# A change to a kernel

A Trainium2 kernel in Tile. Each change is traced through the code before it is run; then its result is given, and at the end why.

## The inputs

From the reference program:

~~~python
D_MODEL = 1024
BATCH = 1
SEQ = 256
DEPTH = 1
SB_HEADS = 8
SB_HEAD_DIM = 64
SB_WIDTH = SB_HEADS * SB_HEAD_DIM
SB_BLOCK = 128
GLA_HEADS = 4
GLA_DK = 64
GLA_DV = 128
GLA_KW = GLA_HEADS * GLA_DK
GLA_VW = GLA_HEADS * GLA_DV
GLA_RANK = 16
GLA_TAU = 16.0
GLA_CHUNK = 64
D_FF = 2816
CONV_WIDTH = 3
EPS = 1e-6
IN_SIZES = (SB_WIDTH, SB_WIDTH, SB_WIDTH,
            GLA_KW, GLA_KW, GLA_VW, GLA_VW,
            GLA_RANK,
            D_MODEL, D_MODEL)
IN_TOTAL = sum(IN_SIZES)
D_POOL = D_MODEL // 2
POOL_WINDOWS = (2, 4, 8, 16)
N_POOL_GROUPS = len(POOL_WINDOWS)
POOL_GROUP_DIM = D_POOL // N_POOL_GROUPS
V_HEAD_DIM = 64
N_HEADS = (D_MODEL // 2) // V_HEAD_DIM
D_ATTN = N_HEADS * V_HEAD_DIM
D_MIX = D_POOL + D_ATTN
QK_NOPE_DIM = 64
QK_ROPE_DIM = 32
QK_DIM = QK_NOPE_DIM + QK_ROPE_DIM
Q_LORA_RANK = D_MODEL // 4
KV_LORA_RANK = D_MODEL // 8
ROPE_THETA = 10000.0
Q_BLOCK = 128
D_IN_PROJ = D_POOL + Q_LORA_RANK + KV_LORA_RANK + QK_ROPE_DIM
N_EXPERTS = 32
def setup_inputs(seed=0):
    out = dict(first_inputs(seed))
    for name, value in second_inputs(seed + 1).items():
        if name != "x":
            out[name + "_2"] = value
    return out
def setup_inputs(seed=0):
    import zlib
    import numpy as np
    out = dict(_drawn_inputs(seed))
    spreads = {}
    factors = {'b_gate': 2.955, 'conv_b': 3.005, 'b_gate_up_2': 8.0, 'b_down_2': 8.0, 'b_router_2': 3.091}
    for name, (base, spread) in spreads.items():
        noise = np.random.default_rng([zlib.crc32(name.encode()), seed]).standard_normal(out[name].shape)
        drawn = base * np.exp(spread * noise) if base else spread * noise
        out[name] = __import__('jax').numpy.asarray(drawn.astype(out[name].dtype))
    for name, factor in factors.items():
        out[name] = (out[name] * factor).astype(out[name].dtype)
    return out
~~~

## The kernel

This version passes the check below. Parts that the changes do not touch are left out, as marked.

~~~python
from contextlib import ExitStack
import numpy as np
import concourse.bass as bass
import concourse.tile as tile
from concourse import mybir
F32 = mybir.dt.float32
F32R = mybir.dt.float32r
BF16 = mybir.dt.bfloat16
I32 = mybir.dt.int32
U32 = mybir.dt.uint32
AF = mybir.ActivationFunctionType
OP = mybir.AluOpType
AX = mybir.AxisListType
PSUM = bass.MemoryType.PSUM
PE = mybir.EngineType.PE
P = 128
T = 256
D = 1024
DC = 8
NF = 22
NE = 32
CAP = 64
EPS = 1e-6
NEG = -1.0e30
RING_A = 3
RING_B = 2
RING_X = 2
RING_C = 4
RING = RING_A + RING_B + RING_X + RING_C
EARLY = 3
QSCALE = 96.0 ** -0.5
ALPHA = 1.702
LIMIT = 7.0
VEC = {}
# ... lines 35 to 40 left out
NVEC = _n
CST = {}
# ... lines 43 to 47 left out
NCST = _n
# ... lines 49 to 60 left out
TWO_PI = 6.283185307179586
MAGIC = 12582912.0
PI_LO = 3.1415925
TWO_PI_PARTS = (6.28125, 0.0019350051879882812, 3.0199159795074593e-07)
W_IN_ORDER = (("gqk", 1536), ("gv", 2048), ("sbq", 0), ("sbk", 512), ("sbv", 1024), ("gr", 2560),
# ... lines 66 to 69 left out
    def put(name, v):
        (a, b), m = (CST[name], c) if name in CST else (CS1[name], c1)
        m[:, a:b] = v
    put("suf", np.where(i[:, None] >= i[None, :], -1.0, 0.0))
    same = (i[:, None] // 64) == (i[None, :] // 64)
# ... lines 75 to 99 left out
def layout(inp):
# ... lines 101 to 136 left out
    o["wo2"] = kp(a["w_out_2"][0])
    o["gf2"] = np.concatenate([col(a["g_ffn_norm_2"]), col(a["g_final_2"])], 1)
    o["wr"] = kp(a["w_router_2"][0])
    o["br"] = a["b_router_2"]
    wgu = a["w_gate_up_2"][0].reshape(NE, 2, 4, P, 2, D)
    wdn = a["w_down_2"][0].reshape(NE, 1, 2, 4, P, D)
    o["wexp"] = np.concatenate([wgu.transpose(0, 4, 1, 3, 2, 5).reshape(NE, 4, P, 4096),
                                wdn.transpose(0, 1, 2, 4, 3, 5).reshape(NE, 2, P, 4096)], 1)
    o["wexp"][NE - 1, 4:6] = wdn[NE - 1, 0].reshape(2, 4, P, 2, 512).transpose(3, 2, 0, 1, 4).reshape(2, P, 4096)
    o["bgu"] = a["b_gate_up_2"][0].reshape(NE, 4, 512).transpose(1, 0, 2).reshape(P, 512)
    o["bdn"] = a["b_down_2"][0]
    return {k: np.ascontiguousarray(v) for k, v in o.items()}
def build(nc, tc, a, out, dump=lambda name, ap: None, upto=99):
    ctx = ExitStack()
    mm = nc.tensor.matmul
# ... lines 152 to 155 left out
    with ctx:
        enter = ctx.enter_context
        enter(tc.manual_schedule(engines={PE, mybir.EngineType.SP}))
        cp = enter(tc.tile_pool(name="cp", bufs=1))
        ring = [enter(tc.tile_pool(name="ra", bufs=RING_A))] * RING_A
        rx = enter(tc.tile_pool(name="rx", bufs=RING_X))
        aux = enter(tc.tile_pool(name="aux", bufs=4, space=PSUM))
        front = ExitStack()
        fenter = front.enter_context
        mmp = fenter(tc.tile_pool(name="mm", bufs=4, space=PSUM))
        hls = [fenter(tc.tile_pool(name="hl", side="right", bufs=2))] * 2
        fc = fenter(tc.tile_pool(name="fc", side="right", bufs=1))
        rs = fenter(tc.tile_pool(name="rs", side="right", bufs=1))
        phase = ExitStack()
        ctx.push(phase)
        def table(name, after=None):
            phase.close()
            with tc.issue_after(after.ins) if after else ExitStack():
                pre = tc.keep_in_program_order(nc.scalar.preload_act_table_set(name))
            phase.enter_context(tc.issue_after(pre.ins if hasattr(pre, "ins") else pre))
        LNEXP = "natural_log_exp_and_others"
        table(LNEXP)
        def load(pool, name, shape, ap, rows=P):
            t = pool.tile(shape, F32, name=name)
            nc.sync.dma_start(out=t if rows == P else t[0:rows, :], in_=ap)
            return t
        def ring_tile():
            ring.append(ring.pop(0))
            return ring[-1].tile([P, 4096], F32, name="w")
        def wload(ap, n=4096):
            t = ring_tile()
            nc.sync.dma_start(out=t[:, :n], in_=ap)
            return t
        def eload(i):
            t = ring_tile()
            cuts = (0, 4096) if i < 6 * NE - 4 else (0, 2048, 4096) if i < 6 * NE - 1 else (0, 2048, 3072, 4096)
            for p, q in zip(cuts, cuts[1:]):
                nc.sync.dma_start(out=t[:, p:q], in_=a["wexp"][i // 6, i % 6, :, p:q])
            return t
        def bank(pool, name):
            return pool.tile([P, 512], F32, name=name)
        xs = ExitStack()
        hl0 = hls[0]
        hls.append(xs.enter_context(tc.tile_pool(name="hx", side="right", bufs=1)))
        def hl_tiles(shape, name=""):
            hls.append(hls.pop(0))
            return [hls[-1].tile(shape, F32R, name=name + n) for n in ("hi", "lo")]
        xhl = rx.tile([P, 4096], F32, name="w")
        halves = [xhl[:, i * 2048:(i + 1) * 2048].rearrange("p (k t) -> p k t", k=DC).bitcast(F32R) for i in range(2)]
        xsq = rx.tile([P, 4096], F32, name="w")
        xT, sq = (xsq[:, i * 2048:(i + 1) * 2048].rearrange("p (k t) -> p k t", k=DC) for i in range(2))
        vecs = load(fc, "vecs", [P, NVEC], a["vecs"])
        for c in range(2):
            nc.sync.dma_start(out=xT[:, 4 * c:4 * c + 4, :], in_=a["xT"][:, 4 * c:4 * c + 4, :])
        w0 = ring_tile()
        for p, q in ((0, 128), (128, 256), (256, 512)):
            nc.sync.dma_start(out=w0[:].rearrange("p (k n) -> p k n", k=DC)[:, :, p:q], in_=a["win"][0, :, :, p:q])
        cst2 = load(cp, "cst2", [P, NCS2], a["cst2"])
        gf2 = load(cp, "gf2", [P, 2 * DC], a["gf2"])
        cst1 = load(fc, "cst1", [P, NCS1], a["cst1"])
        def vec(name, j=0, n=1):
            s = VEC[name][0]
            return vecs[:, s + j:s + j + n]
        def const(name):
            (s, e), t = (CST[name], cst) if name in CST else (CS1[name], cst1)
            return t[:, s:e]
        def const2(name):
            s, e = CS2[name]
            return cst2[:, s:e]
        ident = const2("ident")
        ones = cp.tile([P, P], F32, name="ones")
        nc.vector.memset(ones, 1.0)
        def rstd(ps, n, name, y=None):
            u = rs.tile([P, T], F32, name="rs_u")
            l = rs.tile([P, T], F32, name="rs_l")
            if y is None:
                y = rs.tile([P, T], F32, name=name)
# ... lines 233 to 240 left out
        def split(src, n, name=""):
            hi, lo = hl_tiles([P, n], name)
            act(hi, src, AF.Copy)
            vtt(lo, src, hi[:].bitcast(F32), op=OP.subtract)
            return hi, lo
        def split3(src, k, n):
            hi, lo = hl_tiles([P, 1024])
            hv = hi[:].rearrange("p (k n) -> p k n", k=k)
            lv = lo[:].rearrange("p (k n) -> p k n", k=k)
            act(hv, src, AF.Copy)
            vtt(lv, src, hv.bitcast(F32), op=OP.subtract)
            return hv, lv
        def unit_b(ps, hv, lv, xh, xl, nk, k0=0, k1=None, start=True):
            ks = range(k0, nk if k1 is None else k1)
            for k in ks:
                mm(ps, hv[:, k, :], xh[:, k, :], start=start and k == 0, stop=False, skip_group_check=True)
                mm(ps, hv[:, k, :], xl[:, k, :], start=False, stop=False, skip_group_check=True)
            for k in ks:
                mm(ps, lv[:, k, :], xh[:, k, :], start=False, stop=k == nk - 1, skip_group_check=True)
# ... lines 260 to 300 left out
        def run(gen):
            for _ in gen:
                pass
        def fill(gens, n):
            for _ in range(n):
                while gens:
                    try:
                        next(gens[0])
                        break
                    except StopIteration:
                        gens.pop(0)
        def colsum(sq, nk, ps, start=True, stop=True):
            for k in range(nk):
                mm(ps, ones, sq[:, k, :], start=start and k == 0, stop=stop and k == nk - 1, skip_group_check=True)
# ... lines 315 to 323 left out
        ap1 = ats.enter_context(tc.tile_pool(name="ap1", side="right", bufs=1))
        tp = ats.enter_context(tc.tile_pool(name="tp", side="right", bufs=2))
        cst = load(ap1, "cst", [P, NCST], a["cst"])
        nones = ap1.tile([P, P], F32, name="nones")
# ... lines 328 to 331 left out
        def s2():
            return ap1.tile([P, 512], F32, name="s2", bufs=3)
        wt = {}
        for j, (name, _) in enumerate(W_IN_ORDER):
            wt[name] = (lambda j=j: wload(a["win"][j].rearrange("p k n -> p (k n)")))
        gqk = ap1.tile([P, 4, T], F32, name="gqk")
        gq, gk = gqk[:, 0:2, :], gqk[:, 2:4, :]
        vv = ap1.tile([P, 4, 512], F32, name="vv")
        gv, sbv = vv[:, 0:2, :], vv[:, 2:4, :]
        qk = ap1.tile([P, 8, T], F32, name="qk")
        sbq, sbk = qk[:, 0:4, :], qk[:, 4:8, :]
        gr = ap1.tile([P, 4, T], F32, name="gr")
        gates = ap1.tile([P, 16, T], F32, name="gates")
        r0 = rs.tile([P, T], F32, name="r")
        rcol = fc.tile([P, 2], F32, name="rcol")
        r0b = r0[:].unsqueeze(1).to_broadcast([P, 2, T])
        def ev_cols(dst, scale=None):
            def f(j, ps):
                o, i = dst[:, 2 * j:2 * j + 2, :], ps[:].rearrange("p (a t) -> p a t", a=2)
                if scale is None:
                    vtt(o, i, r0b, op=OP.mult)
                else:
                    stt(o, i, scale, r0b, op0=OP.mult, op1=OP.mult)
            return f
        def ev_gqk(j, ps):
            ev_cols((gq, gk)[j], (0.125, None)[j])(0, ps)
        def ev_rows(dst):
            def f(tt, ps):
                act(dst[:, tt, :], ps, AF.Copy, scale=rcol[:, tt:tt + 1])
            return f
        def later(f):
            yield from f()
# ... lines 364 to 371 left out
        wgs = tuple(ap1.tile([P, DC, 16], F32R, name=n) for n in ("wgh", "wgl"))
# ... lines 373 to 376 left out
        gaT = ap1.tile([16, T], F32, name="gaT")
        vtt(gaT, gaps[:16, :T], r0[0:16, :], op=OP.mult)
        rps = bank(aux, "aux")
        for tt in range(2):
# ... lines 381 to 395 left out
        for tt in range(2):
# ... lines 397 to 400 left out
        ls = ap1.tile([P, 2, 256], F32, name="ls")
# ... lines 402 to 412 left out
        cums = ap1.tile([P, 2, 4, 64], F32, name="ls")
# ... lines 414 to 416 left out
        qdki = ap1.tile([P, 4, T], F32, name="qdki")
        qd, ki = qdki[:, 0:2, :], qdki[:, 2:4, :]
        ke = ap1.tile([P, 2, T], F32, name="ke")
        fl = lambda t: (t if isinstance(t, bass.AP) else t[:]).rearrange("p k t -> p (k t)")
        dec = ap1.tile([P, 2, 4], F32, name="dec")
# ... lines 422 to 433 left out
        gm = ap1.tile([P, 1, 128], I32, name="gm")
        nc.vector.tensor_copy(gm[:, 0, :], const("glamask"))
        attT = ap1.tile([P, 2, 4, 128], F32, name="attT")
        nc.gpsimd.memset(attT, 0.0)
        kps = bank(aux, "aux")
        for tt in range(2):
# ... lines 440 to 450 left out
        ket = ap1.tile([P, 2, 2, 128], F32, name="ls")
# ... lines 452 to 467 left out
        S = ap1.tile([P, 3, 2, 128], F32, name="S")
# ... lines 469 to 474 left out
        og = [bank(aux, "aux") for _ in range(2)]
# ... lines 476 to 487 left out
        og_s = ap1.tile([P, 2, 2, T], F32, name="gqk")
        gsq = ap1.tile([P, 2, 512], F32, name="attT")
# ... lines 490 to 497 left out
        gl = ap1.tile([P, 2, 512], F32, name="qdki")
# ... lines 499 to 504 left out
        bmask = ap1.tile([P, 128], BF16, name="bmask")
        nc.vector.tensor_copy(bmask, const("sbmask"))
        bid = fc.tile([P, 128], BF16, name="bid")
        nc.vector.tensor_copy(bid, ident)
        sh = ap1.tile([P, 4, T], F32R, name="sh")
        sl = ap1.tile([P, 4, T], F32R, name="sl")
        fill(fillers, 5)
        def sb_z(h):
# ... lines 513 to 520 left out
            l = tp.tile([P, 512], F32, name="t1")[:, :384]
            sp = tp.tile([P, 512], F32, name="t2")[:, :384]
# ... lines 523 to 527 left out
        def sb_c(z, sp):
            suf = const("suf")
            mm(z[:, 0:256], suf, sp[:, 0:256], start=False, stop=False, skip_group_check=True)
            mm(z[:, 128:256], nones, sp[:, 256:384], start=False, stop=False, skip_group_check=True)
            mm(z[:, 256:384], suf, sp[:, 256:384], start=False, stop=True, skip_group_check=True)
            w = tp.tile([P, 512], F32, name="t3")[:, :384]
            act(w, z[:, :384], AF.Exp)
            return w
        def sb_o(h, w, ops):
            o = ops[(h % 2) * 64:(h % 2) * 64 + 64, 0:256]
            mm(o, sbv[:, 0, h * 64:(h + 1) * 64], w[:, 0:256], start=True, stop=False, skip_group_check=True)
            mm(o[:, 128:256], sbv[:, 1, h * 64:(h + 1) * 64], w[:, 256:384], start=False, stop=True,
               skip_group_check=True)
        def sb():
            for p in range(4):
                zz = [sb_z(2 * p + i) for i in range(2)]
                yield
                ww = [sb_c(*v) for v in zz]
                yield
                o = bank(mmp, "mm")
                for i in range(2):
                    sb_o(2 * p + i, ww[i], o)
                act(sh[:, p, :], o[:, :T], AF.Copy)
                vtt(sl[:, p, :], o[:, :T], sh[:, p, :].bitcast(F32), op=OP.subtract)
                yield
# ... lines 553 to 557 left out
        for i, _ in enumerate(sb()):
# ... lines 559 to 563 left out
        posi = ap1.tile([P, T], I32, name="posi")
        nc.gpsimd.dma_start(out=posi, in_=a["pos"].to_broadcast([P, T]))
        rope = const("rope")
        cs = fc.tile([P, T], F32, name="cs")
# ... lines 568 to 582 left out
        bg2 = fc.tile([P, 16], F32, name="bg2")
# ... lines 584 to 598 left out
        yh = ap1.tile([P, DC, T], F32R, name="vv")
        yl = ap1.tile([P, DC, T], F32R, name="qk")
        wv = [w[:].rearrange("p (k n) -> p k n", k=4) for w in wb]
        for c2 in range(4):
# ... lines 603 to 610 left out
            ya = tp.tile([P, 512], F32, name="t1")
            yb = tp.tile([P, 512], F32, name="t2")
# ... lines 613 to 624 left out
        def ev_out(t0):
            def f(j, ps):
# ... lines 627 to 631 left out
                q = tp.tile([P, 2, T], F32, name="t3")
# ... lines 633 to 642 left out
        def ffn_split(w, i):
            v = w[:].rearrange("p (k n) -> p k n", k=DC)
            return zip(*[split3(v[:, :, (2 * i + s) * 128:(2 * i + s + 1) * 128], DC, 128) for s in range(2)])
# ... lines 646 to 652 left out
        ring.extend([enter(tc.tile_pool(name="rb", side="left", bufs=RING_B))] * RING_B)
        tp = xs.enter_context(tc.tile_pool(name="fp", side="right", bufs=2))
        table("gelu_apprx_tanh_and_others")
        acc = [bank(aux, "aux") for _ in range(4)]
        apad = [tp.tile([P, T + 2], F32, name="apad%d" % i, bufs=1) for i in range(2)]
# ... lines 658 to 660 left out
        def ffn_pair(j, hv, lv):
# ... lines 662 to 666 left out
            g = tp.tile([P, T], F32, name="ffg")
            vtt(g, ps[:, T:2 * T], rf, op=OP.mult)
            b = tp.tile([P, T], F32, name="ffb")
# ... lines 670 to 674 left out
            hi = tp.tile([P, T], F32R, name="ffh", bufs=4)
            lo = tp.tile([P, T], F32R, name="ffl", bufs=4)
# ... lines 677 to 679 left out
        def ffn_out(k, hv, lv, cs=range(8), first=False, last=False):
            hi, lo = actq[k]
            for c in cs:
                o = acc[c // 2][:, (c % 2) * T:(c % 2 + 1) * T]
                w1 = hv[:, c * 128:(c + 1) * 128]
                w2 = lv[:, c * 128:(c + 1) * 128]
                mm(o, w1, hi, start=first and c % 2 == 0, stop=False, skip_group_check=True)
                mm(o, w1, lo, start=False, stop=False, skip_group_check=True)
                mm(o, w2, hi, start=False, stop=last, skip_group_check=True)
# ... lines 689 to 713 left out
        bX = enter(tc.tile_pool(name="bX", side="left", bufs=1))
        bx = ExitStack()
        b2x = bx.enter_context(tc.tile_pool(name="b2x", side="left", bufs=1))
        X = bX.tile([P, DC, T], F32, name="X")
        vh = b2x.tile([P, DC, T], F32R, name="vh")
        vl = b2x.tile([P, DC, T], F32R, name="vl")
        gfa = fc.tile([P, DC], F32, name="gfa")
# ... lines 721 to 729 left out
        for c2 in range(4):
            q = tp.tile([P, 2, 2, T], F32, name="nsq", bufs=2)
# ... lines 732 to 735 left out
            for i in range(2):
                q_ = tp.tile([P, T], F32, name=("ffh", "ffl")[i], bufs=4)
                vtt(q_, q[:, i, 0, :], q[:, i, 1, :], op=OP.add)
                sums.append(q_)
        y12 = b2x.tile([P, 2, T], F32, name="y12")
        r1, r12 = y12[:, 0, :], y12[:, 1, :]
        r12b = r12.unsqueeze(1).to_broadcast([P, 2, T])
        def norms():
# ... lines 744 to 747 left out
            u12 = tp.tile([P, 2, T], F32, name="u12", bufs=1)
            l12 = tp.tile([P, 2, T], F32, name="l12", bufs=1)
# ... lines 750 to 762 left out
        def ev_qkv(j, ps):
            if j == 0:
                vtt(qkv["qkl"][:, 0:2, :], ps[:].rearrange("p (a t) -> p a t", a=2), r12b, op=OP.mult)
            else:
                vtt(qkv["qkl"][:, 2, :], ps[:, 0:T], r12, op=OP.mult)
                vtt(qkv["kr"], ps[0:64, T:2 * T], r12[0:64, :], op=OP.mult)
# ... lines 769 to 775 left out
        b2 = front.enter_context(tc.tile_pool(name="b2", side="right", bufs=1))
        b3x = ExitStack()
        b3 = b3x.enter_context(tc.tile_pool(name="b3", side="right", bufs=1))
# ... lines 779 to 784 left out
        wexp = [eload(i) for i in range(RING - RING_C - 2)]
        qkl = qkv["qkl"] = b3.tile([P, 3, T], F32, name="qkl")
        krd = b3.tile([P, T], F32, name="kr")
        kr = qkv["kr"] = krd[0:64, :]
        run(head)
        upad = b2.tile([P, 4, T + 16], F32, name="pa")
        nc.gpsimd.memset(upad[:, :, 0:16], 0.0)
        def ev_u(j, ps):
            vtt(upad[:, 2 * j:2 * j + 2, 16:], ps[:].rearrange("p (a t) -> p a t", a=2), r12b, op=OP.mult)
        ufill = [tile_b(w2s[1], DC, vh, vl, ev_u)]
        fill(ufill, 2)
        q2 = b3.tile([P, 3, T], F32, name="diff")
# ... lines 797 to 800 left out
        ra = rb = b3.tile([P, 2, T], F32, name="pt")
# ... lines 802 to 815 left out
        ps = bank(mmp, "mm")
# ... lines 817 to 819 left out
        q4 = b2x.tile([P, 8, T], F32, name="vh")
        k4 = b2x.tile([P, 8, T], F32, name="vl")
        for i in range(2):
            nc.vector.tensor_copy(k4[64:128, 4 * i:4 * i + 4, :], krd[64:128, :].unsqueeze(1).to_broadcast([64, 4, T]))
        V = b3.tile([P, 2, 512], F32, name="V")
# ... lines 825 to 842 left out
        for tt in range(2):
# ... lines 844 to 846 left out
        sA = b2.tile([P, 4, T + 16], F32, name="pb")
        sB = b3.tile([P, 4, T + 16], F32, name="pc")
        W = T + 16
# ... lines 850 to 854 left out
        tmp = b3.tile([P, 4, 16], F32, name="ptmp")
        diff = b3.tile([P, 4, T], F32, name="diff")
        yp = b3.tile([P, 4, T], F32, name="pc")
# ... lines 858 to 863 left out
        q3 = b2.tile([P, 4, T], F32, name="pb")
        mh = b2.tile([P, DC, T], F32R, name="wq")
        ml = [b2.tile([P, 4, T], F32R, name=n) for n in ("wkv", "pa")]
# ... lines 867 to 888 left out
        bmla = b3.tile([P, 128], BF16, name="bmla")
        nc.vector.tensor_copy(bmla, const("mlamask"))
        prt = {}
        def mla_s(h):
# ... lines 893 to 897 left out
            mx = b3.tile([P, 2], F32, name="mx", bufs=3)
# ... lines 899 to 901 left out
            if h % 2 == 0:
                prt[0] = b3.tile([P, 2, 384], F32, name=("qkl", "diff")[(h // 2) % 2])
            pr = prt[0][:, h % 2, :]
            sm = b3.tile([P, 2], F32, name="sm", bufs=3)
# ... lines 906 to 911 left out
        def mla_t(h, pr):
            ps = bank(mmp, "mm")
            for i in range(3):
                nc.tensor.transpose(ps[:, i * 128:(i + 1) * 128], pr[:, i * 128:(i + 1) * 128], ident)
            pt = b3.tile([P, 384], F32, name=("pt", "wpool")[h % 2])
            nc.scalar.copy(pt, ps[:, 0:384])
            return pt
        def mla_o(p, pts):
            ops = bank(mmp, "mm")
            for st_ in range(2):
                for i in range(2):
                    h = 2 * p + i
                    o = ops[i * 64:i * 64 + 64, 128 * st_:256]
                    mm(o, V[:, st_, h * 64:(h + 1) * 64], pts[i][:, 256 * st_:256 + 128 * st_], start=st_ == 0,
                       stop=st_ == 1, skip_group_check=True)
            act(q3[:, p, :], ops[:, 0:T], AF.Square)
            act(mh[:, 4 + p, :], ops[:, 0:T], AF.Copy, scale=vec("out_attn", p))
            stt(ml[1][:, p, :], ops[:, 0:T], vec("out_attn", p), mh[:, 4 + p, :].bitcast(F32),
                op0=OP.mult, op1=OP.subtract)
# ... lines 931 to 945 left out
        def out_part(half, ys, first):
            for k in range(4):
                kc = 4 * half + k
                hi, lo = split(wo2[half][:, k * 1024:(k + 1) * 1024], 1024)
                for tt in range(2):
                    s_ = slice(tt * 128, (tt + 1) * 128)
                    for nh in range(2):
                        n_ = slice(nh * 512, (nh + 1) * 512)
                        for part in range(3):
                            mm(ys[tt][nh], ml[half][:, k, s_] if part == 1 else mh[:, kc, s_], (hi, hi, lo)[part][:, n_],
                               start=first and k == 0 and part == 0, stop=k == 3 and part == 2, skip_group_check=True)
                    yield
        def residual():
            for tt in range(2):
                for c in range(DC):
                    mm(yb[tt][c // 4][:, (c % 4) * 128:(c % 4 + 1) * 128], X[:, c, tt * 128:(tt + 1) * 128], ident,
                       start=c % 4 == 0, stop=False, skip_group_check=True)
                yield
        pm_ = pool_mix()
        hd = heads()
        res = residual()
        outp = [out_part(0, yb, False)]
        next(pm_)
        for step, _ in enumerate(hd):
# ... lines 970 to 974 left out
            if prs_done[0] and len(wexp) < RING - RING_C - 1:
                bx.close()
                ring[:0] = [enter(tc.tile_pool(name="rc", side="left", bufs=1))]
# ... lines 978 to 981 left out
        ring[:0] = [enter(tc.tile_pool(name="re", side="left", bufs=1))]
# ... lines 983 to 985 left out
        x2m = bX.tile([P, 2, D], F32, name="X")
        x2 = x2m
        for tt in range(2):
# ... lines 989 to 992 left out
        for _ in range(3):
            next(op1)
        sta = bank(mmp, "mm")
        for tt in range(2):
# ... lines 997 to 1000 left out
        rt_ = b2.tile([P, 2], F32, name="rt_")
# ... lines 1002 to 1004 left out
        for tt in range(2):
# ... lines 1006 to 1010 left out
        ring[:0] = [enter(tc.tile_pool(name="rd", side="left", bufs=RING_C - 2))] * (RING_C - 2)
        mo = enter(tc.tile_pool(name="mo", side="right", bufs=1))
        rt = ExitStack()
        rp = rt.enter_context(tc.tile_pool(name="rp", side="right", bufs=1))
        pm = rt.enter_context(tc.tile_pool(name="pm", bufs=4, space=PSUM))
# ... lines 1016 to 1020 left out
        def token_rstd(name, src, junk):
            ss = mo.tile([P, 2, 2], F32, name="ss")
# ... lines 1023 to 1025 left out
            u = mo.tile([P, 2], F32, name="tr_u")
            l = mo.tile([P, 2], F32, name="tr_l")
            r = mo.tile([P, 2], F32, name=name)
# ... lines 1029 to 1037 left out
        hT = rp.tile([P, 2, DC, 128], F32, name="hT")
        for tt in range(2):
# ... lines 1040 to 1046 left out
        y = [[bank(aux, "aux") for _ in range(2)] for _ in range(2)]
        def y_init(tt, nh):
            mm(y[tt][nh], ident, x2m[:, tt, nh * 512:(nh + 1) * 512], start=True, stop=False, skip_group_check=True)
        lt = bank(pm, "pm")
        for tt in range(2):
# ... lines 1052 to 1055 left out
        lts = rp.tile([P, T], F32, name="lts")
# ... lines 1057 to 1059 left out
        for tt in range(2):
# ... lines 1061 to 1063 left out
        rm = token_rstd("rm", lambda tt, nh: x2m[:, tt, nh * 512:(nh + 1) * 512],
                        rp.tile([P, 512], F32, name="junk"))
        lg = rp.tile([P, 2, NE], F32, name="lg")
        for tt in range(2):
            stt(lg[:, tt, :], lps[:, tt * NE:(tt + 1) * NE], rm[:, tt:tt + 1], br, op0=OP.mult, op1=OP.add)
        dump("lg", lg)
        mx = rp.tile([P, 2, 8], F32, name="rmx")
        ix = rp.tile([P, 2, 8], U32, name="rix")
        ixf = rp.tile([P, 2, 4], F32, name="rixf")
        g4 = rp.tile([P, 2, 4], F32, name="g4")
        gs = rp.tile([P, 2], F32, name="gs")
        for tt in range(2):
# ... lines 1076 to 1078 left out
        oh = rp.tile([P, 8, NE], F32, name="roh")
        og = rp.tile([P, 8, NE], F32, name="rog")
        flat8 = lambda t: t[:].rearrange("p a b -> p (a b)").unsqueeze(2).to_broadcast([P, 8, NE])
        vtt(oh, const2("iota32").unsqueeze(1).to_broadcast([P, 8, NE]), flat8(ixf), op=OP.is_equal)
        M = rp.tile([P, 2, NE], F32, name="M")
        G = mo.tile([P, 2, NE], F32, name="G")
        nc.vector.tensor_reduce(M, oh[:].rearrange("p (t k) e -> p t e k", t=2), axis=AX.X, op=OP.add)
        ps = bank(pm, "pm")
# ... lines 1087 to 1091 left out
        for tt in range(2):
            mm(tot[:, 0:32], ones, M[:, tt, :], start=tt == 0, stop=tt == 1)
        pos = mo.tile([P, 2, NE], F32, name="pos1")
# ... lines 1095 to 1097 left out
        def onehots(es, scale, name, block=0, pool=None, ts=nc.gpsimd.tensor_scalar):
            t = (pool or wk).tile([P, 2, len(es) * CAP], F32, name=name)
            for i, e in enumerate(es):
                for tt in range(2):
                    ts(t[:, tt, i * CAP:(i + 1) * CAP], iota[:, block * CAP:(block + 1) * CAP], pos[:, tt, e:e + 1],
                       scale(e, tt), op0=OP.is_equal, op1=OP.mult)
            return t
        def rcol(e, tt):
            return rm[:, tt:tt + 1]
        def gcol(e, tt):
            return G[:, tt, e:e + 1]
        first_oh = onehots([0, 1], rcol, "oh", pool=mo, ts=vts)
        for tt in range(2):
# ... lines 1111 to 1114 left out
        vtt(og, oh, flat8(g4), op=OP.mult)
        nc.vector.tensor_reduce(G, og[:].rearrange("p (t k) e -> p t e k", t=2), axis=AX.X, op=OP.add)
        cf = rp.tile([1, 3, NE], F32, name="cf")
        over = rp.tile([1, 8], F32, name="over")
        word = mo.tile([1, 8], I32, name="word")
# ... lines 1120 to 1127 left out
        wk = enter(tc.tile_pool(name="wk", side="right", bufs=1))
        pgu = enter(tc.tile_pool(name="pgu", bufs=1, space=PSUM))
        pg = enter(tc.tile_pool(name="pg", bufs=2, space=PSUM))
        def gather(xg, oh, n, part):
            per = 512 // n
            ps = bank(pg, "tr")
            for j in range(per):
                for tt in range(2):
                    c = part * per + j
                    mm(ps[:, j * n:(j + 1) * n], x2m[:, tt, c * 128:(c + 1) * 128], oh[:, tt, :], start=tt == 0,
                       stop=tt == 1)
            cs_ = slice(part * per, (part + 1) * per)
            vtt(xg[:, cs_, :], ps[:].rearrange("p (a b) -> p a b", a=per),
                gf2[:, cs_].unsqueeze(2).to_broadcast([P, per, n]), op=OP.mult)
        def scatter(og, ot):
            ops = bank(pg, "tr")
            for tt in range(2):
                nc.tensor.transpose(ops[:, tt * 128:(tt + 1) * 128], og[:, tt, :], ident)
            nc.scalar.copy(ot, ops[:, 0:T])
        def hidden(e, xg, wg, wu, um):
            gu = [bank(pgu, "g"), bank(pgu, "u")]
            for i, ws in enumerate((wg, wu)):
                for hf in range(2):
                    q = 32 * (2 * i + hf)
                    mm(gu[i][hf * 64:hf * 64 + 64, :], ident[q:q + 32, q + e:q + e + 1].to_broadcast([32, CAP]),
                       bgu[q:q + 32, :], start=True, stop=False, skip_group_check=True)
                for k in range(DC):
                    for hf in range(2):
                        mm(gu[i][hf * 64:hf * 64 + 64, :], xg[:, k, :],
                           ws[k // 4][:, (k % 4) * D + hf * 512:(k % 4) * D + (hf + 1) * 512],
                           start=False, stop=k == DC - 1, skip_group_check=True)
                t = wk.tile([P, 512], F32, name="sg")
                if i == 0:
                    vts(um, gu[0], LIMIT, None, op0=OP.min)
                    act(t, um, AF.Sigmoid, scale=ALPHA)
                    vtt(um, um, t, op=OP.mult)
                else:
                    vts(t, gu[1], LIMIT, -LIMIT, op0=OP.min, op1=OP.max)
                    stt(um, t, 1.0, um, op0=OP.add, op1=OP.mult)
        def turn(um, at=None):
            ps = bank(pg, "tr")
            for j in range(4):
                nc.tensor.transpose(ps[:, j * 128:(j + 1) * 128], um[:, j * 128:(j + 1) * 128], ident)
            if at is None:
                at = wk.tile([P, 4, 2, CAP], F32, name="sg")
            nc.scalar.copy(at[:], ps[:].rearrange("p (a b c) -> p a b c", a=4, b=2))
            return at
        def down(at, wd):
            ps = bank(pg, "tr")
            for k in range(DC):
                for dh in range(2):
                    mm(ps[dh * 64:dh * 64 + 64, :], at[:, k % 4, k // 4, :],
                       wd[k // 4][:, (k % 4) * D + dh * 512:(k % 4) * D + (dh + 1) * 512],
                       start=k == 0, stop=k == DC - 1, skip_group_check=True)
            return ps
        def down_half(at, wdh):
            ps = bank(pg, "tr")
            for k in range(DC):
                r_ = slice((k % 2) * 64, (k % 2) * 64 + 64)
                mm(ps[r_, :], at[:, k % 4, k // 4, :], wdh[:, k * 512:(k + 1) * 512], start=k < 2, stop=k >= DC - 2,
                   skip_group_check=True)
            return ps
        def over_if(e, block):
            w = words[2 * (block - 1) + e // 16]
            return tc.If(((w >> (e % 16)) & 1) > 0, preferred_fallthrough_block=False)
        def over_hidden(e, wg, wu, room, block):
            xg_ = room[:, 0:512].rearrange("p (k n) -> p k n", k=DC)
            gather(xg_, onehots([e], rcol, "og", block), CAP, 0)
            hidden(e, xg_, wg, wu, room[:, 512:1024])
        def over_down(e, wd, room, block):
            ot_, um_ = room[:, 0:T], room[:, 512:1024]
            scatter(onehots([e, e], gcol, "og", block), ot_)
            at_ = turn(um_)
            for dh, ps in enumerate(down_half(at_, w) for w in wd) if e == NE - 1 else ((None, down(at_, wd)),):
                nc.scalar.copy(um_, ps)
                for tt in range(2):
                    for d_ in range(2) if dh is None else (dh,):
                        r_ = slice(d_ * 64, d_ * 64 + 64) if dh is None else slice(0, 128)
                        mm(y[tt][d_], ot_[r_, tt * 128:(tt + 1) * 128], um_[r_, :], start=False, stop=False,
                           skip_group_check=True)
        def over_now(e, wg, wu, wd, name):
            with over_if(e, 1):
                room = wk.tile([P, 1024], F32, name=name)
                over_hidden(e, wg, wu, room, 1)
                over_down(e, wd, room, 1)
        def over_rest(e, wx, room, block):
            with over_if(e, block):
                for i in range(4):
                    nc.sync.dma_start(out=wx[i], in_=a["wexp"][e, i])
                over_hidden(e, wx[0:2], wx[2:4], room, block)
                for i in range(2):
                    nc.sync.dma_start(out=wx[i], in_=a["wexp"][e, 4 + i])
                over_down(e, wx[0:2], room, block)
                if block < 3:
                    over_rest(e, wx, room, block + 1)
        def combine(ot, ds, tt, rows=slice(0, 128), halves=(0, 1)):
            for dh in halves:
                mm(y[tt][dh], ot[rows, tt * 128:(tt + 1) * 128], ds[rows, dh * 512:(dh + 1) * 512], start=False,
                   stop=False, skip_group_check=True)
        def xg_tile():
            return wk.tile([P, DC, 2 * CAP], F32, name="xg")
        def ot_tile():
            return wk.tile([P, T], F32, name="ot", bufs=2)
        bdn = load(wk, "ds", [P, D], a["bdn"], rows=NE)
        gt = ot_tile()
        oh = first_oh
        xg = xg_tile()
        for part in range(2):
            gather(xg, oh, 2 * CAP, part)
        ot = ot_tile()
        pend = None
        for e in range(NE):
            while len(wexp) < 6 * e + 6:
                wexp.append(eload(len(wexp)))
            wg, wu, wd = (wexp[6 * e + 2 * i:6 * e + 2 * i + 2] for i in range(3))
            odd = e % 2
            um = wk.tile([P, 512], F32, name="um")
            if e == NE - 1:
                for nh in range(2):
                    ps = bank(pg, "tr")
                    for j in range(4):
                        mm(ps[:, j * 128:(j + 1) * 128], ones, diag[:, 4 * nh + j, :], start=True, stop=True)
                    nc.scalar.copy(gfin[:, nh * 512:(nh + 1) * 512], ps)
            if odd and e + 1 < NE:
                oh = onehots([e + 1, e + 2], rcol, "oh", pool=mo)
            hidden(e, xg[:, :, odd * CAP:(odd + 1) * CAP], wg, wu, um)
            if e == 0:
                ps = bank(pg, "tr")
                for tt in range(2):
                    nc.tensor.transpose(ps[0:NE, tt * 128:(tt + 1) * 128], G[:, tt, :], ident)
                nc.scalar.copy(gt[0:NE, :], ps[0:NE, 0:T])
                scatter(onehots([0, 1], gcol, "og"), ot)
                for tt in range(2):
                    for nh in range(2):
                        mm(y[tt][nh], gt[0:NE, tt * 128:(tt + 1) * 128], bdn[0:NE, nh * 512:(nh + 1) * 512], start=False, stop=False,
                           skip_group_check=True)
                first_words = nc.values_load_multi_w_load_instructions(word[:, 0:2], min_val=0, max_val=65535)[1]
            words = first_words
            if odd and e >= EARLY:
                over_now(e, wg, wu, wd, "xg")
            if odd:
                while len(wexp) < min(6 * e + 4 + RING, 6 * NE):
                    wexp.append(eload(len(wexp)))
            if e == 0:
                at = turn(um)
            elif not odd:
                combine(*pend, 0)
                if e < EARLY:
                    at = turn(um)
                combine(*pend, 1)
                if e >= EARLY:
                    over_now(e, wg, wu, wd, "ds")
                    at = turn(um)
            elif e + 1 < NE:
                xg = xg_tile()
                gather(xg, oh, 2 * CAP, 0)
                at = turn(um)
                gather(xg, oh, 2 * CAP, 1)
                ot_next = ot_tile()
                scatter(onehots([e + 1, e + 2], gcol, "og"), ot_next)
            else:
                combine(ot, ds, 0, slice(0, 64))
                at = turn(um, wk.tile([P, 4, 2, 2 * CAP], F32, name="xg")[:, :, :, 0:CAP])
                combine(ot, ds, 1, slice(0, 64))
                ot_last = ot_tile()
                scatter(onehots([e, e], gcol, "og"), ot_last)
            while len(wexp) < min(6 * e + 4 + RING, 6 * NE):
                wexp.append(eload(len(wexp)))
            if not odd:
                ds = wk.tile([P, D], F32, name="ds")
            if e < NE - 1:
                ps = down(at, wd)
                for dh in range(2):
                    nc.scalar.copy(ds[odd * 64:odd * 64 + 64, dh * 512:(dh + 1) * 512], ps[dh * 64:dh * 64 + 64, :])
            if e == NE - 2:
                spare = ring_tile()
                res = [[spare[:, (2 * tt + nh) * 512:(2 * tt + nh + 1) * 512] for nh in range(2)] for tt in range(2)]
                gfin = spare[:, 2048:3072]
                diag = spare[:, 3072:4096].rearrange("p (c n) -> p c n", c=DC)
                for c in range(DC):
                    nc.gpsimd.tensor_scalar(diag[:, c, :], ident, gf2[:, DC + c:DC + c + 1], None, op0=OP.mult)
                _, rest = nc.values_load_multi_w_load_instructions(word[:, 6:7], min_val=0, max_val=262143)
                with tc.If(rest[0] > 0, preferred_fallthrough_block=False):
                    _, words = nc.values_load_multi_w_load_instructions(word[:, 0:6], min_val=0, max_val=65535)
                    wx = [ring_tile() for _ in range(4)]
                    for x in range(NE):
                        over_rest(x, wx, spare[:, 0:1024], 1 if x < EARLY else 2)
            while len(wexp) < min(6 * e + 6 + RING, 6 * NE):
                wexp.append(eload(len(wexp)))
            if odd and e + 1 < NE:
                pend = (ot, ds)
                ot = ot_next
        ds = wk.tile([P, D], F32, name="ds")
        ss = mo.tile([P, 2, 2], F32, name="ss")
        junk = wk.tile([P, 512], F32, name="sg")
        table(LNEXP, nc.scalar.copy(ds[:, 0:512], down_half(at, wd[0])))
        ps = down_half(at, wd[1])
        nc.scalar.copy(ds[:, 512:768], ps[:, 0:256])
        nc.vector.tensor_copy(ds[:, 768:1024], ps[:, 256:512])
        for tt in range(2):
            combine(ot_last, ds, tt, halves=(0,))
            act(junk, y[tt][0], AF.Square, accum_out=ss[:, tt, 0:1])
            vtt(res[tt][0], y[tt][0], gfin[:, 0:512], op=OP.mult)
        for tt in range(2):
            combine(ot_last, ds, tt, halves=(1,))
        u, b, r, l = (mo.tile([P, 2], F32, name=n) for n in ("fin_u", "fin_b", "fin_r", "fin_l"))
        vts(b, ss[:, :, 0], 1.0 / D, EPS, op0=OP.mult, op1=OP.add)
        for tt in range(2):
            c = slice(tt, tt + 1)
            act(junk, y[tt][1], AF.Square, accum_out=ss[:, tt, 1:2])
            act(l[:, c], ss[:, tt, 1:2], AF.Ln, scale=1.0 / D, bias=b[:, c])
# ... lines 1339 to 1344 left out
        for tt in range(2):
            act(res[tt][0], res[tt][0], AF.Copy, scale=rf[tt])
            stt(res[tt][1], y[tt][1], rf[tt], gfin[:, 512:1024], op0=OP.mult, op1=OP.mult)
            for nh in range(2):
                nc.sync.dma_start(out=out[0, tt * 128:(tt + 1) * 128, nh * 512:(nh + 1) * 512], in_=res[tt][nh])
def kernel(**inputs):
    import concourse.bacc as _bacc
    from concourse.bass_utils import run_bass_kernel_spmd as _run
    nc = _bacc.Bacc("TRN2", target_bir_lowering=False, num_devices=1)
    arrays = layout(inputs)
    a = {k: nc.dram_tensor("in_" + k, v.shape, mybir.dt.from_np(v.dtype), kind="ExternalInput").ap()
         for k, v in arrays.items()}
    out = nc.dram_tensor("out_0", (1, T, D), F32, kind="ExternalOutput").ap()
    with tile.TileContext(nc) as tc:
        build(nc, tc, a, out)
    r = _run(nc, [{"in_" + k: v for k, v in arrays.items()}], core_ids=[0])
    return r.results[0]["out_0"]
~~~

## The check

Each version is built for the chip and then run in the instruction-level simulator with its race detector on. The run must end, and the outputs must be finite and agree with the reference within bounds. A version can fail by a data race, a semaphore race, a deadlock, NaN or inf, wrong values, a read of memory that it has not written, or a refusal by the build. The simulator fills memory that was never written with NaN and refuses most reads of bytes that still belong to an earlier tile. Tile gives a tile its slot at its first write; tiles of one tag take their slots in the order in which the code first writes them, while other ready work may be reordered; a deadlock over slots is found when the kernel is built. The race detector takes semaphore waits and drains, with what follows from them, as order. Queue order serves between TensorE's matmuls and transposes, except in the row-tile case below; on another engine it does not order a compute instruction's write after an earlier compute instruction's read, whatever the distance. It also counts as data races, when nothing orders them, two engines on one PSUM bank and 32-partition quadrant, reads included; two matmuls from different row tiles of one tiling mode into one bank and quadrant; and two Pool instructions in which different Q7 cores both read or both write the same 16 partitions, the cores being counted from each operand's start partition. A wait on an engine's compute instruction covers its earlier compute instructions. Most reads of SBUF or PSUM bytes last written under another tensor's name are refused, padding included.

## Change 1, to the kernel above

~~~diff
--- before.py
+++ after.py
@@ -186,9 +186,9 @@
             t = ring_tile()
             nc.sync.dma_start(out=t[:, :n], in_=ap)
             return t
-        def eload(i):
-            t = ring_tile()
-            cuts = (0, 4096) if i < 6 * NE - 4 else (0, 2048, 4096) if i < 6 * NE - 1 else (0, 2048, 3072, 4096)
+        def eload(i, t=None, cuts=(0, 4096)):
+            if t is None:
+                t = ring_tile()
             for p, q in zip(cuts, cuts[1:]):
                 nc.sync.dma_start(out=t[:, p:q], in_=a["wexp"][i // 6, i % 6, :, p:q])
             return t
@@ -1236,19 +1236,13 @@
             gather(xg, oh, 2 * CAP, part)
         ot = ot_tile()
         pend = None
-        for e in range(NE):
+        for e in range(NE - 2):
             while len(wexp) < 6 * e + 6:
                 wexp.append(eload(len(wexp)))
             wg, wu, wd = (wexp[6 * e + 2 * i:6 * e + 2 * i + 2] for i in range(3))
             odd = e % 2
             um = wk.tile([P, 512], F32, name="um")
-            if e == NE - 1:
-                for nh in range(2):
-                    ps = bank(pg, "tr")
-                    for j in range(4):
-                        mm(ps[:, j * 128:(j + 1) * 128], ones, diag[:, 4 * nh + j, :], start=True, stop=True)
-                    nc.scalar.copy(gfin[:, nh * 512:(nh + 1) * 512], ps)
-            if odd and e + 1 < NE:
+            if odd:
                 oh = onehots([e + 1, e + 2], rcol, "oh", pool=mo)
             hidden(e, xg[:, :, odd * CAP:(odd + 1) * CAP], wg, wu, um)
             if e == 0:
@@ -1266,7 +1260,7 @@
             if odd and e >= EARLY:
                 over_now(e, wg, wu, wd, "xg")
             if odd:
-                while len(wexp) < min(6 * e + 4 + RING, 6 * NE):
+                while len(wexp) < min(6 * e + 4 + RING, 6 * NE - 8):
                     wexp.append(eload(len(wexp)))
             if e == 0:
                 at = turn(um)
@@ -1278,58 +1272,79 @@
                 if e >= EARLY:
                     over_now(e, wg, wu, wd, "ds")
                     at = turn(um)
-            elif e + 1 < NE:
+            else:
                 xg = xg_tile()
                 gather(xg, oh, 2 * CAP, 0)
                 at = turn(um)
                 gather(xg, oh, 2 * CAP, 1)
                 ot_next = ot_tile()
                 scatter(onehots([e + 1, e + 2], gcol, "og"), ot_next)
-            else:
-                combine(ot, ds, 0, slice(0, 64))
-                at = turn(um, wk.tile([P, 4, 2, 2 * CAP], F32, name="xg")[:, :, :, 0:CAP])
-                combine(ot, ds, 1, slice(0, 64))
-                ot_last = ot_tile()
-                scatter(onehots([e, e], gcol, "og"), ot_last)
-            while len(wexp) < min(6 * e + 4 + RING, 6 * NE):
+            while len(wexp) < min(6 * e + 4 + RING, 6 * NE - 8):
                 wexp.append(eload(len(wexp)))
             if not odd:
                 ds = wk.tile([P, D], F32, name="ds")
-            if e < NE - 1:
-                ps = down(at, wd)
-                for dh in range(2):
-                    nc.scalar.copy(ds[odd * 64:odd * 64 + 64, dh * 512:(dh + 1) * 512], ps[dh * 64:dh * 64 + 64, :])
-            if e == NE - 2:
-                spare = ring_tile()
-                res = [[spare[:, (2 * tt + nh) * 512:(2 * tt + nh + 1) * 512] for nh in range(2)] for tt in range(2)]
-                gfin = spare[:, 2048:3072]
-                diag = spare[:, 3072:4096].rearrange("p (c n) -> p c n", c=DC)
-                for c in range(DC):
-                    nc.gpsimd.tensor_scalar(diag[:, c, :], ident, gf2[:, DC + c:DC + c + 1], None, op0=OP.mult)
-                _, rest = nc.values_load_multi_w_load_instructions(word[:, 6:7], min_val=0, max_val=262143)
-                with tc.If(rest[0] > 0, preferred_fallthrough_block=False):
-                    _, words = nc.values_load_multi_w_load_instructions(word[:, 0:6], min_val=0, max_val=65535)
-                    wx = [ring_tile() for _ in range(4)]
-                    for x in range(NE):
-                        over_rest(x, wx, spare[:, 0:1024], 1 if x < EARLY else 2)
-            while len(wexp) < min(6 * e + 6 + RING, 6 * NE):
+            ps = down(at, wd)
+            for dh in range(2):
+                nc.scalar.copy(ds[odd * 64:odd * 64 + 64, dh * 512:(dh + 1) * 512], ps[dh * 64:dh * 64 + 64, :])
+            while len(wexp) < min(6 * e + 6 + RING, 6 * NE - 8):
                 wexp.append(eload(len(wexp)))
-            if odd and e + 1 < NE:
+            if odd:
                 pend = (ot, ds)
                 ot = ot_next
+        spare = ring_tile()
+        res = [[spare[:, (2 * tt + nh) * 512:(2 * tt + nh + 1) * 512] for nh in range(2)] for tt in range(2)]
+        gfin = spare[:, 2048:3072]
+        diag = spare[:, 3072:4096].rearrange("p (c n) -> p c n", c=DC)
+        for c in range(DC):
+            nc.gpsimd.tensor_scalar(diag[:, c, :], ident, gf2[:, DC + c:DC + c + 1], None, op0=OP.mult)
+        wx = [ring_tile() for _ in range(4)]
+        _, rest = nc.values_load_multi_w_load_instructions(word[:, 6:7], min_val=0, max_val=262143)
+        with tc.If(rest[0] > 0, preferred_fallthrough_block=False):
+            words = nc.values_load_multi_w_load_instructions(word[:, 0:6], min_val=0, max_val=65535)[1]
+            for x in range(NE):
+                over_rest(x, wx, spare[:, 0:1024], 1 if x < EARLY else 2)
+        words = first_words
+        p, q = NE - 2, NE - 1
+        wgu = [wexp[6 * p:6 * p + 4]] + [[eload(6 * q + i) for i in range(2)]]
+        wgu[1] += [eload(6 * q + 2 + i, wx[i]) for i in range(2)]
+        wdp = [eload(6 * p + 4 + i, wx[2 + i]) for i in range(2)]
+        um = wk.tile([P, 512], F32, name="um")
+        hidden(p, xg[:, :, 0:CAP], wgu[0][0:2], wgu[0][2:4], um)
+        combine(*pend, 0)
+        combine(*pend, 1)
+        over_now(p, wgu[0][0:2], wgu[0][2:4], wdp, "ds")
+        atp = turn(um, spare[:, 0:512].rearrange("p (a b c) -> p a b c", a=4, b=2))
+        wdq = [eload(6 * q + 4, None, (0, 2048, 4096)), eload(6 * q + 5, None, (0, 2048, 3072, 4096))]
+        um = wk.tile([P, 512], F32, name="um")
+        hidden(q, xg[:, :, CAP:2 * CAP], wgu[1][0:2], wgu[1][2:4], um)
+        over_now(q, wgu[1][0:2], wgu[1][2:4], wdq, "xg")
+        atq = turn(um, wk.tile([P, 4, 2, 2 * CAP], F32, name="xg")[:, :, :, 0:CAP])
+        for nh in range(2):
+            ps = bank(pg, "tr")
+            for j in range(4):
+                mm(ps[:, j * 128:(j + 1) * 128], ones, diag[:, 4 * nh + j, :], start=True, stop=True)
+            nc.scalar.copy(gfin[:, nh * 512:(nh + 1) * 512], ps)
+        otq = ot_tile()
+        scatter(onehots([q, q], gcol, "og"), otq)
+        ds = wk.tile([P, D], F32, name="ds")
+        ps = down(atp, wdp)
+        for dh in range(2):
+            nc.scalar.copy(ds[0:64, dh * 512:(dh + 1) * 512], ps[dh * 64:dh * 64 + 64, :])
+        for tt in range(2):
+            combine(ot, ds, tt, slice(0, 64))
         ds = wk.tile([P, D], F32, name="ds")
         ss = mo.tile([P, 2, 2], F32, name="ss")
         junk = wk.tile([P, 512], F32, name="sg")
-        table(LNEXP, nc.scalar.copy(ds[:, 0:512], down_half(at, wd[0])))
-        ps = down_half(at, wd[1])
+        table(LNEXP, nc.scalar.copy(ds[:, 0:512], down_half(atq, wdq[0])))
+        ps = down_half(atq, wdq[1])
         nc.scalar.copy(ds[:, 512:768], ps[:, 0:256])
         nc.vector.tensor_copy(ds[:, 768:1024], ps[:, 256:512])
         for tt in range(2):
-            combine(ot_last, ds, tt, halves=(0,))
+            combine(otq, ds, tt, halves=(0,))
             act(junk, y[tt][0], AF.Square, accum_out=ss[:, tt, 0:1])
             vtt(res[tt][0], y[tt][0], gfin[:, 0:512], op=OP.mult)
         for tt in range(2):
-            combine(ot_last, ds, tt, halves=(1,))
+            combine(otq, ds, tt, halves=(1,))
         u, b, r, l = (mo.tile([P, 2], F32, name=n) for n in ("fin_u", "fin_b", "fin_r", "fin_l"))
         vts(b, ss[:, :, 0], 1.0 / D, EPS, op0=OP.mult, op1=OP.add)
         for tt in range(2):
~~~

### Trace

1. The hunks in order.
 - `eload` takes `t` and `cuts`, and makes a ring tile only when `t is None`.
 - The loop runs `range(NE - 2)`, e = 0..29. The gfin block leaves it, and `oh` is built on every odd e.
 - The load limits become `6 * NE - 8` = 184.
 - The last-expert branch and the `e == NE - 2` block leave the loop.
 - After the loop: `spare`, four `wx`, the overflow `If`, then experts p = 30 and q = 31 by hand. These touch tags `um`, `ds`, `xg`, `ot`, `og`, `sg`, `tr` and ring tag `w`.
 - The tail uses `atq`, `wdq`, `otq`.

2. Load counts. At e = 0 the limits are 15 and then 17. At e = 14 the last limit is 84+6+11 = 101. At e = 28 it is min(185, 184) = 184, so `wexp` holds 0..183. At e = 29 the slice `wexp[174:180]` exists. Afterwards `wexp[6*p:6*p+4]` is 180..183, expert 30's gate and up tiles. Still needed are 184..191: 186 and 187 go to new tiles, 188 and 189 to `wx[0:2]`, 184 and 185 to `wx[2:4]`, 190 and 191 to new tiles. Each of the eight is loaded once, with the right index.

3. Do the eleven ring slots suffice, or does a load wait for something behind it? `ring_tile` rotates 11 entries, so ring tile n takes the place of n-11. `spare` is number 184, in the place of 173, e = 28's second down tile. `wx` are 185..188, in the places of 174..177, e = 29's gate and up. Loads 186 and 187 are numbers 189 and 190, in the places of 178 and 179, e = 29's down tiles. `wdq` are numbers 191 and 192, in the places of 180 and 181, expert 30's gate.
 - Live just before `wdq`: 180..183 (4), spare (1), wx (4), two new: 11 exactly.
 - The line `wdq = [...]` stands after `hidden(p, ...)` and `over_now(p, ...)`, the last readers of 180 and 181. SP is held in code order, and PE reaches both readers without `wdq`; `wdp` and `wgu[1]` come before it on SP. No cycle appears.

4. First-write order. `spare` is first written by the Pool `diag` instructions, `wx[i]` by the DMA inside `over_rest`, number 189 onwards by `eload` after the `If`. That is the order of the `ring_tile` calls. Can `wx`, first written in a conditional, be used outside it? In the passing code `wx` was already first written in one nested `If` and reused in sibling ones, and `room` in `over_now` hands its slot on to tiles written outside. What is new is DMA writes after the outer `If` into tiles first named within it. With the branch not taken, `eload(6 * q + 2 + i, wx[i])` writes all 4096 columns under the name of `wx` before `hidden(q)` reads, and likewise for `wdp`. No old or NaN byte is read. Order against e = 29's matmuls rests on Tile's own tracking, which follows slots and tile accesses and generates all semaphores. The Trainium skill does not say how an untaken branch is balanced; nothing printed shows a gap.

5. Conditional registers. `words` is reassigned in the `If`, then `words = first_words` is restored before `over_now(p)` and `over_now(q)`. `first_words` was loaded at e = 0 with `word[:, 0:2]`, serving block 1 for e // 16 of 0 or 1. `over_rest` uses block 1 for x < 3 and block 2 for the others, so block 1 of experts 30 and 31 still belongs to `over_now`. Every block is treated once.

6. Tiles alive during the overflow `If`. It needs `og`, `sg`, PSUM banks `g`, `u`, `tr`, the `wx` tiles and `spare[:, 0:1024]`. e = 29's `at` (tag `sg`) was consumed by `down(at, wd)`, and its `ps` was copied into `ds`. Still held: `xg` for 30 and 31, `pend`'s `ot` and `ds`, and the next `ot`. None of these tags is asked for inside, so no slot is taken from a live tile.

7. Expert 30.
 - `xg` and `ot` come from e = 29's `oh = onehots([30, 31])` and `scatter(onehots([30, 31]))`; columns 0:64 belong to 30.
 - Tag `ds`, one buffer: `combine(*pend, 0)` and `combine(*pend, 1)` read the old `ds`, then `over_now(p, ..., "ds")` takes the slot, then the new `ds` is written much later. Order is kept.
 - `um` is read by `turn` before the next `um` tile.
 - `turn(um, spare[:, 0:512].rearrange(...))`: 4·2·64 = 512, and `at[:]` on an AP is already used by the passing last-expert call. The ScalarE copy goes from PSUM to SBUF in fp32, which is legal.

8. Does anything overwrite `atp` in `spare[:, 0:512]` before `down(atp, wdp)`? `room` uses those columns only in the earlier `If`. gfin is 2048:3072 and diag 3072:4096. `res[0][0]` is also 0:512, but `vtt(res[0][0], ...)` comes after `down(atp, wdp)` in the code and is the same tile, so the write-after-read dependency is recorded. This is two engines on one region, yet the later write also follows `combine(otq)`, which needs later PE work. It closes.

9. Expert 31. `hidden(q, xg[:, :, CAP:2 * CAP], ...)` reads `xg`, then `over_now(q, ..., "xg")` takes that single slot, then `atq` takes it. With e = 31, `over_down` takes the `down_half` path over the two elements of `wdq`, matching `layout`'s special form of `wexp[NE - 1, 4:6]`. Cuts of 0, 2048, 4096 and 0, 2048, 3072, 4096 cover whole tiles.

10. Tag `ot`, two buffers: `pend`'s and the one for 30 and 31. `otq` is a third, but `scatter` writes it after both `combine(*pend, ...)`. `combine(ot, ds, tt, slice(0, 64))` reads rows 0:64 of `ds`, written by the two copies of `ps[dh * 64:...]`; rows 64:128 are neither written nor read there. The final `ds` is a fresh tile, filled in 0:512, 512:768 and 768:1024, all rows.

11. PSUM banks. The `tr` tag has two buffers. In code order come `turn` p, the optional overflow, `turn` q, two gfin groups, `scatter`, `down`, and two `down_half`. Each bank is copied out by ScalarE or VectorE before its second successor needs it, and none of those copies waits for a later PE instruction. The PSUM page of the Trainium skill requires bank-guarded access, and separate tiles hold separate banks with tracked handover. `y` is read by `act` only after the last write to that bank; combines into other banks may run beside it. In `down(atp)` both halves start in their own quadrants 0-63 and 64-127, so the `start` of one does not clear the other.

12. gfin. `diag` is filled by Pool from `ident` and `gf2` before the `If`; the `ones` matmuls come after. `gfin` is complete before `vtt(res[tt][0], ..., gfin[:, 0:512])`. The activation table change still hangs on the first `down_half` copy, after both sigmoids in program order. `junk` takes `sg` after `hidden(q)`.

13. Names. The rebinding of `p` and `q` does not reach the inner functions that bind their own (`hidden`'s `q`, `eload`'s loop). `wd`, `at` and `ot_last` no longer appear in the printed tail. Lines 1339-1344 are left out. No new tag or pool is added, and no existing tag gets a larger tile or more `bufs`, so space does not grow.

14. Weighing. Slot counts, first-write order, indices and conditional coverage all fit. The riskiest new access is the DMA into `wx` after an `If` that may have skipped its first write; it is closed by the full 4096-column `eload` before `hidden(q)` and `down(atp, wdp)` read, with Tile's tracking for the earlier readers. What remains is unseen treatment of DMA semaphores around that branch. The forecast is that the version passes.

Verdict before the run: it passes the check (chance of passing: 79 in 100).

### Result

The version passed the check.

## Why change 1 passed

A near version deadlocked:

~~~text
DeadlockException: Deadlock detected!
Tile w_20806 (needed by I-20807, InstDMACopy from kernel.py::193) is waiting for a slot of tag 'w' (without tag= or offset=, a tile's tag is its name) of pool 'ra' (bufs=3); all of that tag's slots are held by w_11722, w_11999, w_12000.
If the tiles on a line above must be live at the same time, raise bufs= for their tag or give some of them another tag.
  line 1373, in kernel: with tile.TileContext(nc) as tc:
~~~

From that version to this one:

~~~diff
--- before.py
+++ after.py
@@ -1261,5 +1261,5 @@
                 over_now(e, wg, wu, wd, "xg")
             if odd:
-                while len(wexp) < min(6 * e + 4 + RING, 6 * NE - 6):
+                while len(wexp) < min(6 * e + 4 + RING, 6 * NE - 8):
                     wexp.append(eload(len(wexp)))
             if e == 0:
@@ -1280,5 +1280,5 @@
                 ot_next = ot_tile()
                 scatter(onehots([e + 1, e + 2], gcol, "og"), ot_next)
-            while len(wexp) < min(6 * e + 4 + RING, 6 * NE - 6):
+            while len(wexp) < min(6 * e + 4 + RING, 6 * NE - 8):
                 wexp.append(eload(len(wexp)))
             if not odd:
@@ -1287,5 +1287,5 @@
             for dh in range(2):
                 nc.scalar.copy(ds[odd * 64:odd * 64 + 64, dh * 512:(dh + 1) * 512], ps[dh * 64:dh * 64 + 64, :])
-            while len(wexp) < min(6 * e + 6 + RING, 6 * NE - 6):
+            while len(wexp) < min(6 * e + 6 + RING, 6 * NE - 8):
                 wexp.append(eload(len(wexp)))
             if odd:
~~~

The easiest place to break was the ring hand-over after the loop. The limits `6 * NE - 8` = 184 stop `wexp` at index 183, so `spare` is ring tile 184, `wx` are 185 to 188, and loads 186 and 187 are tiles 189 and 190. Those take the places of 178 and 179, e = 29's down tiles, whose readers lie earlier on PE. Only `wdq`, tiles 191 and 192, takes over expert 30's gate, and it is issued after `over_now(p, ...)`.

With `6 * NE - 6` = 186, two more loads come first. `spare` is 186, `wx` are 187 to 190, and loads 186 and 187 become tiles 191 and 192, in the places of 180 and 181. Their DMAs stand on SP ahead of `wdp`. Tile 191 waits for tile 180's last reader, which is in `over_now(p, ...)`. That `If` is scheduled as one unit and also reads `wdp`, and `wdp`'s DMAs are queued behind tile 191's on SP: a cycle.

The message names a DMA whose `w` tile finds pool `ra` full. The holders are likely tile 180 (w_11722) and `wx[2]`, `wx[3]` (w_11999, w_12000, adjacent as made in one comprehension). The deciding rule comes from the code and message: a tile waits for the slot's last reader, and SP keeps code order.

The trace in hindsight. The forecast was right. Step 3 decided it: it placed tiles 189 and 190 on 178 and 179, put `wdq` on 180 and 181 behind their last readers, and noted that `wdp` precedes `wdq` on SP. In the near version the tiles that take the places of 180 and 181 stand ahead of `wdp` on SP instead. No step that the forecast rests on proved false. One phrase of step 4 is wrong: the tiles of `wx` are named before the outer `If`, by `wx = [ring_tile() for _ in range(4)]`, and are only first written inside it. The recounted limits 15, 17, 101 and 184, the eight remaining loads and the eleven live slots agree with the code. Steps 4 and 14 left open the DMAs into `wx` after a possibly untaken `If`, resting on Tile's own tracking; the pass settles that for the build and the simulated run, not for the chip.

To carry over. When loads are taken out of a rotating-ring loop and issued by hand, number every ring tile and check that each load queued on SP ahead of another takes a slot whose last reader does not need that other load.
